# A change to a kernel

A Trainium2 kernel in Tile for eight cores. Each change is traced through the code before it is run; then its result is given, and at the end why.

## The inputs

From the reference program:

~~~python
D_MODEL = 2048
BATCH = 1
SEQ = 512
DEPTH = 1
CHUNK = 64
Q_BLOCK = 128
HEAD_DIM = 128
N_FOX_HEADS = D_MODEL // (2 * HEAD_DIM)
N_RET_HEADS = D_MODEL // (2 * HEAD_DIM)
D_FOX = N_FOX_HEADS * HEAD_DIM
D_RET = N_RET_HEADS * HEAD_DIM
D_MIX = D_FOX + D_RET
D_IN = 3 * D_FOX + N_FOX_HEADS + 4 * D_RET
N_GROUPS = 4
EXPERTS_PER_GROUP = 8
N_EXPERTS = N_GROUPS * EXPERTS_PER_GROUP
TOP_K = 2
D_EXPERT = D_MODEL // 4
MOE_BLOCK = 128
ROPE_BASE = 10000.0
EPS = 1e-6
FORGET_BIAS_INIT = 3.0
kernel_name = "hybrid_fox_retention_hmoe_adaln"
_drawn_inputs = setup_float32
def setup_float32(seed: int = 0) -> dict:
    key = jax.random.key(0)
    ks = jax.random.split(key, 20)
    L, D = DEPTH, D_MODEL
    nrm = jax.random.normal
    return {
        "x": nrm(ks[0], (BATCH, SEQ, D), jnp.float32),
        "c": nrm(ks[1], (BATCH, D), jnp.float32),
        "w_ada": nrm(ks[2], (L, D, 6 * D), jnp.float32) * D ** -0.5,
        "b_ada": 0.02 * nrm(ks[3], (L, 6 * D), jnp.float32),
        "norm1_w": 1.0 + 0.01 * nrm(ks[4], (L, D), jnp.float32),
        "w_in": nrm(ks[5], (L, D, D_IN), jnp.float32) * D ** -0.5,
        "forget_bias": FORGET_BIAS_INIT + 0.1 * nrm(ks[6], (L, N_FOX_HEADS), jnp.float32),
        "q_norm_w": 1.0 + 0.01 * nrm(ks[7], (L, HEAD_DIM), jnp.float32),
        "k_norm_w": 1.0 + 0.01 * nrm(ks[8], (L, HEAD_DIM), jnp.float32),
        "ret_norm_w": 1.0 + 0.01 * nrm(ks[9], (L, D_RET), jnp.float32),
        "w_out": nrm(ks[10], (L, D_MIX, D), jnp.float32) * D_MIX ** -0.5,
        "norm2_w": 1.0 + 0.01 * nrm(ks[11], (L, D), jnp.float32),
        "w_coarse": nrm(ks[12], (L, D, N_GROUPS), jnp.float32) * D ** -0.5,
        "b_coarse": 0.01 * nrm(ks[13], (L, N_GROUPS), jnp.float32),
        "w_fine": nrm(ks[14], (L, N_GROUPS, D, EXPERTS_PER_GROUP), jnp.float32) * D ** -0.5,
        "b_fine": 0.01 * nrm(ks[15], (L, N_GROUPS, EXPERTS_PER_GROUP), jnp.float32),
        "w1": nrm(ks[16], (L, N_EXPERTS, D, D_EXPERT), jnp.float32) * D ** -0.5,
        "w3": nrm(ks[17], (L, N_EXPERTS, D, D_EXPERT), jnp.float32) * D ** -0.5,
        "w2": nrm(ks[18], (L, N_EXPERTS, D_EXPERT, D), jnp.float32) * D_EXPERT ** -0.5,
    }
def setup_float32(seed=0):
    import zlib
    import numpy as np
    out = dict(_drawn_inputs(seed))
    spreads = {}
    factors = {'norm1_w': 4.779,
     'forget_bias': 2.883,
     'q_norm_w': 5.334,
     'k_norm_w': 4.419,
     'ret_norm_w': 3.284,
     'norm2_w': 2.886,
     'b_coarse': 3.705,
     'b_fine': 6.961}
    for name, (base, spread) in spreads.items():
        noise = np.random.default_rng([zlib.crc32(name.encode()), seed]).standard_normal(out[name].shape)
        drawn = base * np.exp(spread * noise) if base else spread * noise
        out[name] = __import__('jax').numpy.asarray(drawn.astype(out[name].dtype))
    for name, factor in factors.items():
        out[name] = (out[name] * factor).astype(out[name].dtype)
    return out
def setup_inputs():
    return {k: jnp.asarray(v).astype(jnp.bfloat16) for k, v in setup_float32(0).items()}
~~~

## The kernel

This version passes the check below.

~~~python
import numpy as np
import ml_dtypes
from contextlib import ExitStack
import concourse.bass as bass
import concourse.tile as tile
from concourse import mybir
from concourse.kernels.custom_comms.mesh import tile_mesh_allgather_device, tile_mesh_alltoall_device
F32 = mybir.dt.float32
BF = mybir.dt.bfloat16
F16 = mybir.dt.float16
AF = mybir.ActivationFunctionType
OP = mybir.AluOpType
AX = mybir.AxisListType
EPS = 1e-6
NEG = -1.0e30
GROUPS = [list(range(8))]
def input_shard_spec():
    return {}
def _consts():
    p = np.arange(128)
    c = {}
    k = np.arange(512)
    c["identb"] = np.eye(128, dtype=ml_dtypes.bfloat16)
    sel = np.zeros((12, 512), np.float32)
    for i in range(12):
        sel[i, (i % 4) * 128:(i % 4 + 1) * 128] = 1.0
    c["pack"] = np.concatenate([
        np.where(p[None, :] > p[:, None], NEG, 0.0),
        (p[:, None] < p[None, :]).astype(np.float32),
        np.broadcast_to(np.arange(1, 257, dtype=np.float32)[None, :], (128, 256)),
        -(p[:, None] <= p[None, :]).astype(np.float32)], 1).astype(ml_dtypes.bfloat16)
    c["selk"] = sel.astype(ml_dtypes.bfloat16)
    pos = np.arange(512, dtype=np.float32)
    theta = (np.float32(10000.0) ** (-np.arange(64, dtype=np.float32) / np.float32(64))).astype(np.float32)
    ang = (pos[:, None] * theta[None, :]).astype(np.float32)
    cs = np.stack([np.cos(ang), np.sin(ang)], 1).astype(np.float32)
    c["cs"] = cs.reshape(4, 128, 2, 64).transpose(1, 0, 2, 3).copy()
    lg = np.log(1.0 - 2.0 ** (-5.0 - np.arange(8)))
    d = k[None, :] - p[:, None]
    dt = np.where(d >= 0, np.exp(lg[:, None, None] * np.maximum(d, 0)) * 128.0 ** -0.5, 0.0)
    c["dt"] = dt.astype(np.float32)
    return c
def kernel(tc, ins, outs):
    nc = tc.nc
    out = outs[0]
    V, S, G, T, SY = nc.vector, nc.scalar, nc.gpsimd, nc.tensor, nc.sync
    PE = mybir.EngineType.PE
    pid = nc.partition_id()
    ds = bass.ds
    C = _consts()
    dc = {n: nc.inline_tensor(a, name="k_" + n) for n, a in C.items()}
    K = 1024
    es = ExitStack()
    with es:
        both = {mybir.EngineType.DVE, mybir.EngineType.Activation}
        keep = es.enter_context(tc.tile_pool(name="keep", bufs=1))
        big = es.enter_context(tc.tile_pool(name="big", bufs=1))
        tmp = es.enter_context(tc.tile_pool(name="tmp", bufs=2))
        ps = es.enter_context(tc.tile_pool(name="ps", bufs=8, space=bass.MemoryType.PSUM))
        es.enter_context(tc.manual_schedule(engines={PE, mybir.EngineType.SP}))
        def PS(shape, dt=F32):
            return ps.tile(shape, dt, name="psb", tag="b")
        def A(name, shape, dt, off):
            return big.tile(shape, dt, name=name, bufs=1, offset=int(off * K))
        def KP(name, shape, dt=F32):
            return keep.tile(shape, dt, name=name)
        def T2(name, shape, dt=F32):
            return tmp.tile(shape, dt, name=name, tag="t2", bufs=4)
        def T1(name, shape, dt=F16):
            return tmp.tile(shape, dt, name=name, tag="t1", bufs=6)
        epsc = KP("epsc", [128, 1])
        V.memset(epsc[:], EPS)
        def rsqrt(o, i, n):
            S.activation(o, i, AF.Ln, scale=1.0 / n, bias=epsc[:])
            S.activation(o, o, AF.Exp, scale=-0.5)
        stream = []
        def load(o, i, depth=3):
            d = SY.dma_start(o, i)
            if depth is None:
                return
            if len(stream) >= depth:
                tc.add_manual_dep(d.ins, stream[-depth].ins.name,
                                  mybir.DependencyInfo(mybir.DependencyClass.Sync, mybir.DependencyReason.DATA),
                                  reason="bounded number of loads in flight")
            stream.append(d)
        S.preload_act_table_set("natural_log_exp_and_others")
        vt = KP("vt", [128, 128], BF)
        ct = KP("ct", [128, 16], BF)
        ident = KP("ident", [128, 128], BF)
        fb = KP("fb", [128, 1], BF)
        qkr = KP("qkr", [128, 3, 128], BF)
        ba = ins["b_ada"][0].rearrange("(j c) -> j c", j=6)[:, ds(pid * 256, 256)]
        SY.dma_start(ident[:], dc["identb"][:, :])
        S.dma_start(ct[:], ins["c"][0].rearrange("(p k) -> p k", p=128))
        S.dma_start(vt[0:16, :], ins["norm1_w"][0].rearrange("(k p) -> k p", p=128))
        S.dma_start(vt[32:44, :], ba.rearrange("j (h p) -> j h p", p=128))
        S.dma_start(vt[16:32, :], ins["norm2_w"][0].rearrange("(k p) -> k p", p=128))
        wa_src = ins["w_ada"][0].rearrange("(p k) c -> p k c", k=16)
        wa = {}
        def load_ada(j, off, depth=3):
            wa[j] = A("wa%d" % j, [128, 16, 256], BF, off)
            for q in range(2):
                load(wa[j][:, q * 8:q * 8 + 8, :], wa_src[:, q * 8:q * 8 + 8, ds(pid * 256 + j * 2048, 256)], depth)
        xn = A("xn", [128, 4, 2048], BF, 0)
        x_src = ins["x"][0].rearrange("(t p) d -> p t d", p=128)
        load_ada(1, 96, 3)
        load_ada(0, 104, 3)
        for t in range(4):
            load(xn[:, t, :], x_src[:, t, :])
        win = [A("win%d" % i, [128, 16, 128], BF, 64 + 4 * i) for i in range(7)]
        wf = KP("wf", [128, 16, 8], BF)
        pack = KP("pack", [128, 640], BF)
        selk = KP("selk", [12, 512], BF)
        maskn, tri, iota, ntri = pack[:, 0:128], pack[:, 128:256], pack[:, 256:512], pack[:, 512:640]
        cst = A("cst", [128, 4, 2, 64], F32, 136)
        dtab = A("dtab", [128, 512], F32, 140)
        win_src = ins["w_in"][0].rearrange("(k p) c -> p k c", p=128)
        segs = dict(qa=0, ka=1024, va=2048, qb=3080, kb=4104, vb=5128, gb=6152)
        order = ["qa", "ka", "va", "qb", "kb", "gb", "vb"]
        for i, sname in enumerate(order):
            load(win[i][:], win_src[:, :, ds(pid * 128 + segs[sname], 128)])
            if i == 1:
                load(wf[:], win_src[:, :, 3072:3080], None)
                load(pack[:], dc["pack"][:, :], None)
                load(selk[:], dc["selk"][:, :], None)
                load(fb[:], ins["forget_bias"][0][ds(pid, 1)].partition_broadcast(128), None)
                load(qkr[:, 2, :], ins["ret_norm_w"][0][ds(pid * 128, 128)].partition_broadcast(128), None)
            if i == 0:
                load(qkr[:, 0, :], ins["q_norm_w"][0].partition_broadcast(128), None)
                load(qkr[:, 1, :], ins["k_norm_w"][0].partition_broadcast(128), None)
            if i == 3:
                load(cst[:], dc["cs"][:, :, :, :], None)
            if i == 4:
                load(dtab[:], dc["dt"][:, :, :][ds(pid, 1)].rearrange("o p q -> (o p) q"), None)
        wrb = KP("wrb", [128, 2, 36], BF)
        brow = KP("brow", [128, 36], BF)
        load_ada(4, 48)
        load(wrb[:, :, 0:4], ins["w_coarse"][0][ds(pid * 256, 256), :].rearrange("(h p) e -> p h e", p=128), None)
        load_ada(3, 56)
        for h in range(2):
            load(wrb[:, h, 4:36].rearrange("p (g e) -> p g e", g=4),
                 ins["w_fine"][0][:, ds(pid * 256 + h * 128, 128), :].rearrange("g p e -> p g e"), None)
        load(brow[:, 0:4], ins["b_coarse"][0].partition_broadcast(128), None)
        load(brow[:, 4:36], ins["b_fine"][0].rearrange("g e -> (g e)").partition_broadcast(128), None)
        load_ada(2, 112)
        load_ada(5, 120)
        wout = A("wout", [128, 16, 256], BF, 128)
        wo_src = ins["w_out"][0].rearrange("(k p) c -> p k c", p=128)
        for q in range(2):
            load(wout[:, q * 8:q * 8 + 8, :], wo_src[:, q * 8:q * 8 + 8, ds(pid * 256, 256)])
        wz = KP("wz", [128, 512], BF)
        V.memset(wz[:], 0.0)
        ones = KP("ones", [128, 128], BF)
        V.memset(ones[:], 1.0)
        nonef = KP("nonef", [128, 128])
        V.memset(nonef[:], -1.0)
        onef = KP("onef", [128, 1])
        V.memset(onef[:], 1.0)
        wts = []
        SLOT = [96, 16, 0, 64, 48, 80, 32]
        for e in range(4):
            for nm in ("w1", "w3", "w2"):
                i = len(wts)
                rows = 16 if nm != "w2" else 4
                cols = 512 if nm != "w2" else 2048
                wts.append(A("x%d" % i, [128, rows, cols], BF, SLOT[i % 7]))
        def load_w(i):
            e, nm = i // 3, ("w1", "w3", "w2")[i % 3]
            w = wts[i]
            src = ins[nm][0][ds(pid * 4 + e, 1)].rearrange("o (k p) f -> p (o k) f", p=128)
            for q in range(4):
                if nm == "w2":
                    load(w[:, :, q * 512:(q + 1) * 512], src[:, :, q * 512:(q + 1) * 512])
                else:
                    load(w[:, q * 4:(q + 1) * 4, :], src[:, q * 4:(q + 1) * 4, :])
        def warm(n):
            wp = PS([128, 512])
            for _ in range(n):
                T.matmul(wp[:], wz[:, 0:128], wz[:], start=True, stop=True)
        pv = PS([128, 64], BF)
        T.transpose(pv[:, 0:44], vt[0:44, :], ident[0:44, 0:44])
        vec = KP("vec", [128, 64])
        V.tensor_copy(vec[:, 0:44], pv[:, 0:44])
        ce = KP("ce", [128, 16])
        S.activation(ce[:], ct[:], AF.Exp, scale=-1.0)
        V.tensor_scalar(ce[:], ce[:], 1.0, None, OP.add)
        V.reciprocal(ce[:], ce[:])
        V.tensor_tensor(ce[:], ce[:], ct[:], OP.mult)
        chl = KP("chl", [128, 16, 2], BF)
        V.tensor_copy(chl[:, :, 0], ce[:])
        V.tensor_tensor(chl[:, :, 1], ce[:], chl[:, :, 0], OP.subtract)
        i16 = KP("i16", [128, 128], F16)
        V.tensor_copy(i16[:], ident[:])
        identf = KP("identf", [128, 128])
        V.tensor_copy(identf[:], ident[:])
        mods = KP("mods", [128, 6, 2])
        m2 = KP("m2", [128, 6, 2])
        def ada(js):
            pm = PS([128, 6, 2, 2])
            for a, j in enumerate(js):
                for h in range(2):
                    for k in range(16):
                        T.matmul(pm[:, a, h, :], wa[j][:, k, h * 128:(h + 1) * 128], chl[:, k, :],
                                 start=(k == 0), stop=(k == 15))
            for a, j in enumerate(js):
                V.tensor_reduce(m2[:, j, :], pm[:, a, :, :], AX.X, OP.add)
                V.tensor_tensor(mods[:, j, :], m2[:, j, :], vec[:, 32 + 2 * j:34 + 2 * j], OP.add)
        ada([1, 0])
        ev1 = KP("ev1", [128, 8, 4])
        snd1 = KP("snd1", [128, 4])
        V.tensor_copy(snd1[:], mods[:, 0:2, :].rearrange("p j h -> p (j h)"))
        tile_mesh_allgather_device(tc, ev1[:], snd1[:], "R p f -> S p R f", replica_groups=GROUPS, stream="1")
        a1 = KP("a1", [128, 8, 2])
        ssq = KP("ssq", [128, 8])
        rstd = KP("rstd", [128, 4])
        junk = A("junk", [128, 2, 2048], BF, 144)
        xh = A("xh", [128, 4, 2048], F16, 16)
        h1 = A("h1", [128, 16, 512], F16, 32)
        xo = A("xo", [128, 4, 256], BF, 160)
        xoT = KP("xoT", [128, 2, 512], BF)
        warm(8)
        xm = ExitStack()
        xm.enter_context(tc.manual_schedule(engines=both))
        for t in range(5):
            if t < 4:
                S.activation(junk[:, 0, 0:1280], xn[:, t, 0:1280], AF.Square, accum_out=ssq[:, t:t + 1])
                V.tensor_tensor_reduce(junk[:, 1, 0:768], xn[:, t, 1280:2048], xn[:, t, 1280:2048], 1.0, 0.0,
                                       OP.mult, OP.add, ssq[:, 4 + t:5 + t])
            if t > 0:
                V.tensor_scalar(xh[:, t - 1, :], xn[:, t - 1, :], rstd[:, t - 1:t], None, OP.mult)
            if t < 4:
                V.tensor_tensor(ssq[:, t:t + 1], ssq[:, t:t + 1], ssq[:, 4 + t:5 + t], OP.add)
                rsqrt(rstd[:, t:t + 1], ssq[:, t:t + 1], 2048.0)
        V.scalar_tensor_tensor(a1[:], ev1[:, :, 2:4], 1.0, vec[:, 0:16].rearrange("p (r h) -> p r h", h=2), OP.add, OP.mult)
        for t in range(4):
            G.tensor_copy(xo[:, t, :], xn[:, t, ds(pid * 256, 256)])
        for hf in range(2):
            for kk in range(8):
                px = PS([128, 2, 256], F16)
                for k in range(2):
                    for t in range(2):
                        c0 = (kk * 2 + k) * 128
                        T.transpose(px[:, k, t * 128:(t + 1) * 128], xh[:, hf * 2 + t, c0:c0 + 128], i16[:])
                for k2 in range(2):
                    k = kk * 2 + k2
                    sc, sh = a1[:, k // 2, k % 2:k % 2 + 1], ev1[:, k // 2, k % 2:k % 2 + 1]
                    o = h1[:, k, hf * 256:hf * 256 + 256]
                    if kk in (1, 4, 6):
                        S.activation(o, px[:, k2, :], AF.Identity, scale=sc, bias=sh)
                    else:
                        V.tensor_scalar(o, px[:, k2, :], sc, sh, OP.mult, OP.add)
            if hf == 0:
                warm(4)
        xm.close()
        va = KP("va", [128, 4, 128], F16)
        vb = KP("vb", [128, 4, 128], F16)
        wsg = KP("wsg", [128, 4, 128])
        qT = KP("qT", [128, 512], F16)
        kT = KP("kT", [128, 512], F16)
        qbT = KP("qbT", [128, 512], F16)
        kbT = KP("kbT", [128, 512], F16)
        wrow = KP("wrow", [128, 128])
        def seg(w, n=128):
            z = PS([128, 4, n])
            for t in range(4):
                for k in range(16):
                    T.matmul(z[:, t, :], h1[:, k, t * 128:(t + 1) * 128], w[:, k, 0:n], start=(k == 0), stop=(k == 15))
            return z
        def flip(nat, dst):
            pt = PS([128, 512], F16)
            for t in range(4):
                T.transpose(pt[:, t * 128:(t + 1) * 128], nat[:, t, :], i16[:])
            S.copy(dst, pt[:])
        def ssum(z, sname):
            sq = T2("sq_" + sname, [128, 4, 128])
            S.activation(sq[:], z[:], AF.Square)
            ss = tmp.tile([128, 4], F32, name="ss")
            V.tensor_reduce(ss[:], sq[:], AX.X, OP.add)
            rsqrt(ss[:], ss[:], 128.0)
            return ss
        def rope(z):
            co = cst[:, :, 0, :].unsqueeze(2).to_broadcast([128, 4, 2, 64])
            si = cst[:, :, 1, :].unsqueeze(2).to_broadcast([128, 4, 2, 64])
            zz = z[:].rearrange("p t (h c) -> p t h c", h=2)
            r1 = T2("r1", [128, 4, 2, 64])
            r2 = T2("r2", [128, 4, 2, 64])
            V.tensor_tensor(r1[:], zz, co, OP.mult)
            V.tensor_tensor(r2[:], zz, si, OP.mult)
            nat = T1("natr", [128, 4, 128])
            V.tensor_tensor(nat[:, :, 0:64], r1[:, :, 0, :], r2[:, :, 1, :], OP.subtract)
            V.tensor_tensor(nat[:, :, 64:128], r1[:, :, 1, :], r2[:, :, 0, :], OP.add)
            return nat
        zq = seg(win[0])
        sq_ = ssum(zq, "q")
        V.scalar_tensor_tensor(wrow[:], qkr[:, 0, :], 128.0 ** -0.5, qkr[:, 1, :], OP.mult, OP.mult)
        qn = T1("qn", [128, 4, 128])
        for t in range(4):
            V.scalar_tensor_tensor(qn[:, t, :], zq[:, t, :], sq_[:, t:t + 1], wrow[:], OP.mult, OP.mult)
        for h in range(2):
            px = PS([128, 512], BF)
            for t in range(4):
                T.transpose(px[:, t * 128:(t + 1) * 128], xo[:, t, h * 128:(h + 1) * 128], ident[:])
            S.copy(xoT[:, h, :], px[:])
        zk = seg(win[1])
        sk_ = ssum(zk, "k")
        kn = T1("kn", [128, 4, 128])
        V.tensor_tensor(kn[:], zk[:], sk_[:].unsqueeze(2).to_broadcast([128, 4, 128]), OP.mult)
        zf = seg(wf, 8)
        ntrf = KP("ntrf", [128, 128])
        V.tensor_copy(ntrf[:], ntri)
        fbf = KP("fbf", [128, 1])
        V.tensor_copy(fbf[:], fb[:])
        fz = KP("fz", [128, 4])
        V.tensor_scalar(fz[:], zf[:, :, ds(pid, 1)].rearrange("p t o -> p (t o)"), fbf[:], None, OP.add)
        na = KP("na", [128, 4])
        V.scalar_tensor_tensor(na[:], fz[:], -1.0, fz[:], OP.mult, OP.min)
        S.activation(na[:], na[:], AF.Exp)
        S.activation(na[:], na[:], AF.Ln, bias=1.0)
        lf = KP("lf", [128, 4])
        V.scalar_tensor_tensor(lf[:], fz[:], 0.0, na[:], OP.min, OP.subtract)
        flip(qn, qT[:])
        zv = seg(win[2])
        S.copy(va[:], zv[:])
        flip(kn, kT[:])
        pc = PS([128, 4])
        T.matmul(pc[:], ntrf[:], lf[:], start=True, stop=False, skip_group_check=True)
        for d in range(1, 4):
            T.matmul(pc[:, d:4], nonef[:], lf[:, 0:4 - d], start=False, stop=(d == 3), skip_group_check=True)
        n3 = KP("n3", [128, 3, 4], BF)
        cr = KP("cr", [128, 4])
        V.tensor_copy(cr[:], pc[:])
        V.tensor_copy(n3[:, 0, :], cr[:])
        V.tensor_tensor(cr[:], cr[:], n3[:, 0, :], OP.subtract)
        V.tensor_copy(n3[:, 1, :], cr[:])
        V.tensor_tensor(cr[:], cr[:], n3[:, 1, :], OP.subtract)
        V.tensor_copy(n3[:, 2, :], cr[:])
        pcT = PS([12, 128], BF)
        T.transpose(pcT[:], n3[:].rearrange("p a b -> p (a b)"), ident[:])
        cT = KP("cT", [12, 128], BF)
        V.tensor_copy(cT[:], pcT[:])
        mineF = KP("mineF", [128, 512], F16)
        mineR = KP("mineR", [128, 512], F16)
        phs = []
        def fox_scores(t):
            n = (t + 1) * 128
            sp = PS([128, 512])
            T.matmul(sp[:, 0:n], qT[:, t * 128:n], kT[:, 0:n], start=True, stop=False, skip_group_check=True)
            T.matmul(sp[:, t * 128:n], ident[:], maskn, start=False, stop=False, skip_group_check=True)
            for k in range(t + 1):
                T.matmul(sp[:, k * 128:(k + 1) * 128], selk[:, k * 128:(k + 1) * 128], cT[:],
                         start=False, stop=(k == t), skip_group_check=True)
            mx = tmp.tile([128, 1], F32, name="mx", bufs=4)
            V.tensor_reduce(mx[:], sp[:, 0:n], AX.X, OP.max, negate=True)
            ph = T1("ph", [128, 512])
            l = tmp.tile([128, 1], F32, name="l", bufs=4)
            S.activation(ph[:, 0:n], sp[:, 0:n], AF.Exp, bias=mx[:], accum_out=l[:])
            V.reciprocal(l[:], l[:])
            V.tensor_scalar(ph[:, 0:n], ph[:, 0:n], l[:], None, OP.mult)
            phs.append(ph)
        pts = {}
        def fox_T(t):
            pp = PS([128, 4, 128], F16)
            for k in range(t + 1):
                T.transpose(pp[:, k, :], phs[t][:, k * 128:(k + 1) * 128], i16[:])
            pts[t] = T1("pTt", [128, 4, 128])
            S.copy(pts[t][:, 0:t + 1, :], pp[:, 0:t + 1, :])
        def fox_PV(t):
            po = PS([128, 128])
            for k in range(t + 1):
                T.matmul(po[:], va[:, k, :], pts[t][:, k, :], start=(k == 0), stop=(k == t))
            V.tensor_copy(mineF[:, t * 128:(t + 1) * 128], po[:])
        zqb = seg(win[3])
        for t in range(4):
            fox_scores(t)
        zkb = seg(win[4])
        qbn = rope(zqb)
        for t in range(4):
            fox_T(t)
        for t in range(4):
            fox_PV(t)
        evF = A("evF", [128, 8, 512], F16, 144)
        tile_mesh_allgather_device(tc, evF[:], mineF[:], "R p f -> S p R f", replica_groups=GROUPS, stream="F")
        kbn = rope(zkb)
        flip(qbn, qbT[:])
        zg = seg(win[5])
        eg = T2("eg", [128, 4, 128])
        V.tensor_scalar(eg[:], zg[:], -1.0, 40.0, OP.mult, OP.min)
        S.activation(eg[:], eg[:], AF.Exp)
        S.activation(eg[:], eg[:], AF.Ln, bias=1.0)
        S.activation(eg[:], eg[:], AF.Exp, scale=-1.0)
        V.tensor_tensor(wsg[:], zg[:], eg[:], OP.mult)
        V.tensor_tensor(wsg[:], wsg[:], qkr[:, 2, :].unsqueeze(1).to_broadcast([128, 4, 128]), OP.mult)
        flip(kbn, kbT[:])
        PTr = A("PTr", [128, 4, 512], F16, 160)
        for k in range(4):
            st = PS([128, 512])
            n = 512 - 128 * k
            T.matmul(st[:, 0:n], kbT[:, k * 128:(k + 1) * 128], qbT[:, k * 128:512], start=True, stop=True)
            V.tensor_tensor(PTr[:, k, k * 128:512], st[:, 0:n], dtab[:, 0:n], OP.mult)
        zvb = seg(win[6])
        S.copy(vb[:], zvb[:])
        po = PS([128, 4, 128])
        for t in range(4):
            for k in range(t + 1):
                T.matmul(po[:, t, :], PTr[:, k, t * 128:(t + 1) * 128], vb[:, k, :], start=(k == 0), stop=(k == t))
        so_ = ssum(po, "o")
        ob = T1("ob", [128, 4, 128])
        for t in range(4):
            V.scalar_tensor_tensor(ob[:, t, :], po[:, t, :], so_[:, t:t + 1], wsg[:, t, :], OP.mult, OP.mult)
        ada([4, 3])
        flip(ob, mineR[:])
        evR = A("evR", [128, 8, 512], F16, 152)
        tile_mesh_allgather_device(tc, evR[:], mineR[:], "R p f -> S p R f", replica_groups=GROUPS, stream="R")
        pms = [PS([128, 512]) for _ in range(2)]
        ada([2, 5])
        for h in range(2):
            for r in range(8):
                T.matmul(pms[h][:], wout[:, r, h * 128:(h + 1) * 128], evF[:, r, :], start=(r == 0), stop=False)
        a2o = KP("a2o", [128, 2])
        V.scalar_tensor_tensor(a2o[:], mods[:, 4, :], 1.0, vec[:, ds(pid * 2 + 16, 2)], OP.add, OP.mult)
        wrp = KP("wrp", [128, 2, 36])
        wrf = KP("wrf", [128, 2, 36])
        sh2b = T2("sh2b", [128, 2, 128])
        for h in range(2):
            V.tensor_scalar(wrp[:, h, :], wrb[:, h, :], a2o[:, h:h + 1], None, OP.mult)
            V.tensor_copy(wrf[:, h, :], wrb[:, h, :])
            V.tensor_copy(sh2b[:, h, :], mods[:, 3, h:h + 1].to_broadcast([128, 128]))
        pg = PS([128, 36])
        for h in range(2):
            T.matmul(pg[:], sh2b[:, h, :], wrf[:, h, :], start=(h == 0), stop=(h == 1))
        snd3 = KP("snd3", [128, 190])
        V.tensor_copy(snd3[:, 148:154], mods[:, 3:6, :].rearrange("p j h -> p (j h)"))
        V.tensor_copy(snd3[:, 154:190], pg[:, 0:36])
        warm(2)
        for i in range(7):
            load_w(i)
        x1T = A("x1T", [128, 2, 512], F32, 136)
        sqT = A("sqT", [128, 2, 512], BF, 140)
        x1b = A("x1b", [128, 2, 512], BF, 160)
        x1s = A("x1s", [128, 4, 256], BF, 162)
        for h in range(2):
            for r in range(8):
                T.matmul(pms[h][:], wout[:, 8 + r, h * 128:(h + 1) * 128], evR[:, r, :], start=False, stop=(r == 7))
            V.scalar_tensor_tensor(x1T[:, h, :], pms[h][:], mods[:, 2, h:h + 1], xoT[:, h, :], OP.mult, OP.add)
            S.activation(sqT[:, h, :], x1T[:, h, :], AF.Square)
            V.tensor_copy(x1b[:, h, :], x1T[:, h, :])
        pl = PS([128, 4, 37])
        for h in range(2):
            for t in range(4):
                T.matmul(pl[:, t, 0:36], x1T[:, h, t * 128:(t + 1) * 128], wrp[:, h, :],
                         start=(h == 0 and t == 0), stop=(h == 1), skip_group_check=True)
        for h in range(2):
            for t in range(4):
                T.matmul(pl[:, t, 36:37], sqT[:, h, t * 128:(t + 1) * 128], ones[:, 0:1],
                         start=False, stop=(h == 1), skip_group_check=True)
        V.tensor_copy(snd3[:, 0:148], pl[:].rearrange("p a b -> p (a b)"))
        ev3 = A("ev3", [128, 8, 190], F32, 144)
        tile_mesh_allgather_device(tc, ev3[:], snd3[:], "R p f -> S p R f", replica_groups=GROUPS, stream="3")
        pxb = PS([128, 4, 256], BF)
        for t in range(4):
            for h in range(2):
                T.transpose(pxb[:, t, h * 128:(h + 1) * 128], x1b[:, h, t * 128:(t + 1) * 128], ident[:])
        S.copy(x1s[:], pxb[:])
        xall = A("xall", [128, 8, 1024], BF, 112)
        tile_mesh_allgather_device(tc, xall[:], x1s[:].rearrange("p t c -> p (t c)"), "R p f -> S p R f", replica_groups=GROUPS, stream="x")
        dyn = [PS([128, 4, 128]) for _ in range(6)]
        for d in dyn:
            V.memset(d[:], 0.0)
        dyn_i = [0]
        def DB():
            dyn_i[0] += 1
            return dyn[dyn_i[0] % 6]
        es.enter_context(tc.manual_schedule(engines=both))
        lsum = KP("lsum", [128, 148])
        V.tensor_reduce(lsum[:], ev3[:, :, 0:148].rearrange("p r f -> p f r"), AX.X, OP.add)
        bias = KP("bias", [128, 36])
        V.tensor_reduce(bias[:], ev3[:, :, 154:190].rearrange("p r f -> p f r"), AX.X, OP.add)
        V.tensor_tensor(bias[:], bias[:], brow[:], OP.add)
        ev2 = KP("ev2", [128, 8, 6])
        V.tensor_copy(ev2[:], ev3[:, :, 148:154])
        g2c = KP("g2c", [128, 8, 2])
        V.tensor_copy(g2c[:], ev2[:, :, 4:6])
        a2 = KP("a2", [128, 8, 2])
        V.scalar_tensor_tensor(a2[:], ev2[:, :, 2:4], 1.0, vec[:, 16:32].rearrange("p (r h) -> p r h", h=2), OP.add, OP.mult)
        l4 = lsum[:].rearrange("p (t f) -> p t f", t=4)
        rs2 = KP("rs2", [128, 4])
        rsqrt(rs2[:], l4[:, :, 36], 2048.0)
        lg = KP("lg", [128, 4, 36])
        for t in range(4):
            V.scalar_tensor_tensor(lg[:, t, :], l4[:, t, 0:36], rs2[:, t:t + 1], bias[:], OP.mult, OP.add)
        cm = KP("cm", [128, 4])
        V.tensor_reduce(cm[:], lg[:, :, 0:4], AX.X, OP.max)
        dcx = KP("dcx", [128, 4, 4])
        V.tensor_tensor(dcx[:], lg[:, :, 0:4], cm[:].unsqueeze(2).to_broadcast([128, 4, 4]), OP.subtract)
        gneg = KP("gneg", [128, 4, 4])
        V.tensor_scalar(gneg[:], dcx[:], 0.0, NEG, OP.is_lt, OP.mult)
        fm = KP("fm", [128, 4, 32])
        V.tensor_tensor(fm[:].rearrange("p t (g e) -> p t g e", g=4), lg[:, :, 4:36].rearrange("p t (g e) -> p t g e", g=4),
                        gneg[:].unsqueeze(3).to_broadcast([128, 4, 4, 8]), OP.add)
        t1 = KP("t1", [128, 4])
        V.tensor_reduce(t1[:], fm[:], AX.X, OP.max)
        k1 = KP("k1", [128, 4, 32])
        V.tensor_tensor(k1[:], fm[:], t1[:].unsqueeze(2).to_broadcast([128, 4, 32]), OP.is_equal)
        fm2 = KP("fm2", [128, 4, 32])
        V.scalar_tensor_tensor(fm2[:], k1[:], 2 * NEG, fm[:], OP.mult, OP.add)
        t2_ = KP("t2_", [128, 4])
        V.tensor_reduce(t2_[:], fm2[:], AX.X, OP.max)
        ecx = KP("ecx", [128, 4, 4])
        S.activation(ecx[:], dcx[:], AF.Exp)
        pgr = KP("pgr", [128, 4])
        ed = KP("ed", [128, 4])
        V.tensor_tensor(ed[:], t2_[:], t1[:], OP.subtract)
        S.activation(ed[:], ed[:], AF.Exp)
        sil = KP("sil", [128, 4])
        S.activation(sil[:], ed[:], AF.Silu)
        k2 = KP("k2", [128, 4, 32])
        V.tensor_tensor(k2[:], fm2[:], t2_[:].unsqueeze(2).to_broadcast([128, 4, 32]), OP.is_equal)
        k1o, k2o = k1[:, :, ds(pid * 4, 4)], k2[:, :, ds(pid * 4, 4)]
        sel = KP("sel", [128, 4, 4], BF)
        V.tensor_tensor(sel[:], k1o, k2o, OP.add)
        ssel = KP("ssel", [128, 4], BF)
        with nc.allow_low_precision("small whole numbers are exact in bf16"):
            V.tensor_reduce(ssel[:], sel[:].rearrange("p t e -> p e t"), AX.X, OP.add)
        warm(26)
        pp_ = PS([128, 32])
        s2 = sel[:].rearrange("p t e -> p (t e)")
        T.matmul(pp_[:, 0:16], tri, s2, start=True, stop=False, skip_group_check=True)
        for d in range(1, 4):
            T.matmul(pp_[:, 4 * d:16], ones[:], s2[:, 0:16 - 4 * d], start=False, stop=(d == 3), skip_group_check=True)
        T.matmul(pp_[:, 16:20], ones[:], ssel[:], start=True, stop=True, skip_group_check=True)
        for d in range(1, 4):
            T.matmul(pp_[:, 20 + d:24], ones[:], ssel[:, 0:4 - d], start=(d == 1), stop=(d == 3), skip_group_check=True)
        warm(8)
        pos1 = KP("pos1", [128, 4, 4])
        V.tensor_scalar(pos1[:].rearrange("p t e -> p (t e)"), pp_[:, 0:16], 1.0, None, OP.add)
        cntf = KP("cntf", [128, 8])
        V.memset(cntf[:, 4:5], 0.0)
        V.tensor_scalar(cntf[:, 0:4], pp_[:, 16:20], 1.0, 128.0, OP.max, OP.min)
        V.tensor_scalar(cntf[:, 5:8], pp_[:, 21:24], 0.0, 256.0, OP.max, OP.min)
        V.tensor_scalar(cntf[:, 7:8], cntf[:, 7:8], 128.0, None, OP.max)
        cnt = KP("cnt", [128, 8], mybir.dt.int32)
        V.tensor_copy(cnt[:], cntf[:])
        srs = KP("srs", [128, 4, 4])
        V.tensor_tensor(srs[:], sel[:], rs2[:].unsqueeze(2).to_broadcast([128, 4, 4]), OP.mult)
        nsrs = KP("nsrs", [128, 4])
        V.tensor_scalar(nsrs[:], srs[:, :, 3], -1.0, None, OP.mult)
        Gm = A("Gm", [128, 4, 4, 128], BF, 156)
        Sg = A("Sg", [128, 4, 256], BF, 152)
        ST = A("ST", [128, 2, 512], BF, 160)
        XG = A("XG", [128, 16, 4, 128], BF, 128)
        YT = A("YT", [128, 16, 384], BF, 112)
        Y = A("Y", [128, 2, 2048], BF, 144)
        for t in range(4):
            for e in range(4):
                if e == 3:
                    ga = T1("ga", [128, 128], F32)
                    S.activation(ga[:], iota[:, 0:128], AF.Abs, scale=-1.0, bias=pos1[:, t, e:e + 1])
                    S.activation(Gm[:, t, e, :], ga[:], AF.Relu, scale=nsrs[:, t:t + 1], bias=srs[:, t, e:e + 1])
                else:
                    V.tensor_scalar(Gm[:, t, e, :], iota[:, 0:128], pos1[:, t, e:e + 1], srs[:, t, e:e + 1], OP.is_equal, OP.mult)
        safe = "the vector engine clamps every value before it is stored"
        def regs(eng, a, b, lo, hi):
            return nc.values_load_multi_w_load_instructions(
                cnt[0:1, a:b], engines=[eng], min_val=lo, max_val=hi,
                skip_runtime_bounds_check_because=safe)[1]
        n_pe = regs(PE, 0, 4, 1, 128)
        s_v = regs(mybir.EngineType.DVE, 4, 7, 0, 256)
        s_s = regs(mybir.EngineType.Activation, 7, 8, 128, 256)
        RE = [T.shape_register(e) for e in range(4)]
        for e in range(4):
            T.move_shape([RE[e]], [[(1, n_pe[e])]])
        def first(k, m_, w, p_):
            for m in range(4):
                T.matmul(p_[:, m, :].shape_from_register(RE[m_]), w[:, k, m * 128:(m + 1) * 128],
                         XG[:, k, m_, :].shape_from_register(RE[m_]),
                         start=(k == 0 and m == 0), stop=(k == 15), skip_group_check=True)
        V.tensor_reduce(pgr[:], ecx[:], AX.X, OP.add)
        gd = KP("gd", [128, 4])
        V.scalar_tensor_tensor(gd[:], ed[:], 1.0, pgr[:], OP.add, OP.mult)
        V.reciprocal(gd[:], gd[:])
        V.tensor_tensor(ed[:], ed[:], gd[:], OP.mult)
        gp1 = KP("gp1", [128, 4, 4])
        u1 = KP("u1", [128, 4, 4])
        u2 = KP("u2", [128, 4, 4])
        g1p = KP("g1p", [128, 4])
        g2p = KP("g2p", [128, 4])
        V.tensor_tensor(gp1[:], pos1[:], cntf[:, 4:8].unsqueeze(1).to_broadcast([128, 4, 4]), OP.add)
        V.tensor_tensor(u1[:], k1o, gp1[:], OP.mult)
        V.tensor_tensor(u2[:], k2o, gp1[:], OP.mult)
        V.tensor_reduce(g1p[:], u1[:], AX.X, OP.add)
        V.tensor_reduce(g2p[:], u2[:], AX.X, OP.add)
        def gates(t, part):
            if part == 0:
                V.tensor_scalar(Sg[:, t, :], iota, g1p[:, t:t + 1], gd[:, t:t + 1], OP.is_equal, OP.mult)
            if part == 1:
                gbt[t] = T1("gb", [128, 256], BF)
                V.tensor_scalar(gbt[t][:], iota, g2p[:, t:t + 1], ed[:, t:t + 1], OP.is_equal, OP.mult)
            if part == 2:
                V.tensor_tensor(Sg[:, t, :], Sg[:, t, :], gbt[t][:], OP.add)
        gbt = {}
        acc0 = [dyn[4], dyn[5]]
        for k in range(18):
            if k < 16:
                px = dyn[k % 4]
                for t in range(4):
                    for e in range(4):
                        T.matmul(px[:, e, :].shape_from_register(RE[e]),
                                 xall[:, k // 2, t * 256 + (k % 2) * 128:t * 256 + (k % 2) * 128 + 128],
                                 Gm[:, t, e, :].shape_from_register(RE[e]), start=(t == 0 and e == 0), stop=(t == 3), skip_group_check=True)
                sc, sh = a2[:, k // 2, k % 2:k % 2 + 1], ev2[:, k // 2, k % 2:k % 2 + 1]
                if k % 2:
                    S.activation(XG[:, k, :, :], px[:], AF.Identity, scale=sc, bias=sh)
                else:
                    V.tensor_scalar(XG[:, k, :, :], px[:], sc, sh, OP.mult, OP.add)
                gates(k // 4, k % 4)
            if k >= 2:
                first(k - 2, 0, wts[0], acc0[0])
                first(k - 2, 0, wts[1], acc0[1])
        x1o = A("x1o", [128, 4, 256], BF, 158)
        for q in range(4):
            G.tensor_copy(x1o[:, q, :], xall[:, ds(2 * q + pid % 2, 1), ds(pid // 2 * 256, 256)].rearrange("p o c -> p (o c)"))
        g2s = g2c[:].rearrange("p r h -> p (r h)")
        Pf = A("Pf", [128, 3, 2048], F32, 80)
        Pb = A("Pb", [128, 2048], BF, 104)
        PY = [A("PY%d" % q, [128, 8, 256], BF, 32 + 4 * q) for q in range(4)]
        RY = [A("RY%d" % q, [128, 8, 256], BF, 16 + 4 * q) for q in range(4)]
        FA = [A("FA%d" % q, [128, 8, 256], BF, 128 + 4 * q) for q in range(4)]
        fin = [A("fin%d" % q, [128, 256], BF, 156 + q * 0.5) for q in range(4)]
        def hidden(e):
            if e == 0:
                pa, pb = acc0
            else:
                pa, pb = DB(), DB()
                for w, p_ in ((wts[3 * e], pa), (wts[3 * e + 1], pb)):
                    for k in range(16):
                        first(k, e, w, p_)
                        if e == 3 and k % 4 == 3 and (k < 15 or w is wts[9]):
                            warm(2)
            sa = T2("sa", [128, 4, 128])
            S.activation(sa[:], pa[:], AF.Silu)
            hid = T1("hid", [128, 4, 128], BF)
            V.tensor_tensor(hid[:], sa[:], pb[:], OP.mult)
            return hid
        def wide(e, q):
            py = DB()
            for j in range(4):
                cb = q * 4 + j
                for m in range(4):
                    T.matmul(py[:, j, :].shape_from_register(RE[e]), wts[3 * e + 2][:, m, cb * 128:(cb + 1) * 128],
                             hids[e][:, m, :].shape_from_register(RE[e]), start=(m == 0), stop=(m == 3))
            if e == 3:
                for j in range(4):
                    cb = q * 4 + j
                    S.activation(YT[:, cb, ds(s_s[0], 128)], py[:, j, :], AF.Identity, scale=g2s[:, cb:cb + 1])
            else:
                V.tensor_tensor(YT[:, q * 4:q * 4 + 4, ds(s_v[e], 128)], py[:],
                                g2s[:, q * 4:q * 4 + 4].unsqueeze(2).to_broadcast([128, 4, 128]), OP.mult)
        def turn(b, q):
            pt = PS([128, 512], BF)
            for j in range(4):
                T.transpose(pt[:, j * 128:(j + 1) * 128], YT[:, q * 4 + j, b * 128:(b + 1) * 128], ident[:])
            S.copy(Y[:, b, q * 512:(q + 1) * 512], pt[:])
        def pre(q):
            cs = slice(q * 512, q * 512 + 512)
            for t in range(4):
                pd = DB()[:].rearrange("p a b -> p (a b)")
                T.matmul(pd, ST[:, 0, t * 128:(t + 1) * 128], Y[:, 0, cs], start=True, stop=True)
                if t == 3:
                    S.copy(Pb[:, cs], pd)
                else:
                    (S.copy if t == 1 else V.tensor_copy)(Pf[:, t, cs], pd)
        def combine(q):
            cs = slice(q * 512, q * 512 + 512)
            for t in (0, 3, 1, 2):
                pd = DB()[:].rearrange("p a b -> p (a b)")
                o = PY[q][:, t * 2:t * 2 + 2, :].rearrange("p s c -> p (s c)")
                T.matmul(pd, ST[:, 1, t * 128:(t + 1) * 128], Y[:, 1, cs], start=True, stop=(t < 3))
                if t == 3:
                    T.matmul(pd, ident[:], Pb[:, cs], start=False, stop=True)
                    S.copy(o, pd)
                else:
                    V.tensor_tensor(o, pd, Pf[:, t, cs], OP.add)
            tile_mesh_alltoall_device(tc, RY[q][:], PY[q][:], "R p S f -> S p R f", replica_groups=GROUPS, stream="y%d" % q)
        def total(q):
            pf_ = PS([128, 256])
            for r in range(8):
                T.matmul(pf_[:], ident[:], RY[q][:, r, :], start=(r == 0), stop=False)
            T.matmul(pf_[:], ident[:], x1o[:, q, :], start=False, stop=True)
            V.tensor_copy(fin[q][:], pf_[:])
            tile_mesh_allgather_device(tc, FA[q][:], fin[q][:], "R p f -> S p R f", replica_groups=GROUPS, stream="f%d" % q)
            (SY if q % 2 else S).dma_start(
                out[0].rearrange("(t p) (q c) -> q p t c", p=128, q=4)[q],
                FA[q][:].rearrange("p (t h) c -> p t (h c)", t=4))
        hids = {0: hidden(0)}
        load_w(7)
        load_w(8)
        hids[1] = hidden(1)
        for q in range(4):
            wide(0, q)
        load_w(9)
        load_w(10)
        load_w(11)
        for x in range(2):
            pst = PS([128, 512], BF)
            for t in range(4):
                T.transpose(pst[:, t * 128:(t + 1) * 128], Sg[:, t, x * 128:(x + 1) * 128], ident[:])
            S.copy(ST[:, x, :], pst[:])
        for q in range(4):
            wide(1, q)
        hids[2] = hidden(2)
        for q in range(4):
            wide(2, q)
            if q > 0:
                turn(0, q - 1)
            if q > 1:
                pre(q - 2)
        turn(0, 3)
        pre(2)
        pre(3)
        hids[3] = hidden(3)
        wide(3, 0)
        warm(1)
        wide(3, 1)
        turn(1, 0)
        for q in range(4):
            if q < 2:
                wide(3, q + 2)
            if q < 3:
                turn(1, q + 1)
            combine(q)
        for q in range(4):
            total(q)
~~~

## The check

Each version is built for the chip and then run in the instruction-level simulator with its race detector on. The run must end, and the outputs must be finite and agree with the reference within bounds. A version can fail by a data race, a semaphore race, a deadlock, NaN or inf, wrong values, a read of memory that it has not written, or a refusal by the build. The simulator fills memory that was never written with NaN and refuses most reads of bytes that still belong to an earlier tile. Tile gives a tile its slot at its first write; tiles of one tag take their slots in the order in which the code first writes them, while other ready work may be reordered; a deadlock over slots is found when the kernel is built.

## Change 1, to the kernel above

~~~diff
--- before.py
+++ after.py
@@ -255,10 +255,10 @@
         va = KP("va", [128, 4, 128], F16)
         vb = KP("vb", [128, 4, 128], F16)
         wsg = KP("wsg", [128, 4, 128])
-        qT = KP("qT", [128, 512], F16)
-        kT = KP("kT", [128, 512], F16)
-        qbT = KP("qbT", [128, 512], F16)
-        kbT = KP("kbT", [128, 512], F16)
+        qT = A("qT", [128, 512], F16, 92)
+        kT = A("kT", [128, 512], F16, 93)
+        qbT = A("qbT", [128, 512], F16, 94)
+        kbT = A("kbT", [128, 512], F16, 95)
         wrow = KP("wrow", [128, 128])
         def seg(w, n=128):
             z = PS([128, 4, n])
@@ -338,8 +338,8 @@
         T.transpose(pcT[:], n3[:].rearrange("p a b -> p (a b)"), ident[:])
         cT = KP("cT", [12, 128], BF)
         V.tensor_copy(cT[:], pcT[:])
-        mineF = KP("mineF", [128, 512], F16)
-        mineR = KP("mineR", [128, 512], F16)
+        mineF = A("mineF", [128, 512], F16, 142)
+        mineR = A("mineR", [128, 512], F16, 143)
         phs = []
         def fox_scores(t):
             n = (t + 1) * 128
@@ -544,12 +544,12 @@
         V.tensor_tensor(srs[:], sel[:], rs2[:].unsqueeze(2).to_broadcast([128, 4, 4]), OP.mult)
         nsrs = KP("nsrs", [128, 4])
         V.tensor_scalar(nsrs[:], srs[:, :, 3], -1.0, None, OP.mult)
-        Gm = A("Gm", [128, 4, 4, 128], BF, 156)
-        Sg = A("Sg", [128, 4, 256], BF, 152)
-        ST = A("ST", [128, 2, 512], BF, 160)
+        Gm = A("Gm", [128, 4, 4, 128], BF, 150)
+        Sg = A("Sg", [128, 4, 256], BF, 156)
+        ST = KP("ST", [128, 2, 512], BF)
         XG = A("XG", [128, 16, 4, 128], BF, 128)
-        YT = A("YT", [128, 16, 384], BF, 112)
-        Y = A("Y", [128, 2, 2048], BF, 144)
+        YT = A("YT", [128, 16, 384], BF, 144)
+        Y = A("Y", [128, 2, 2048], BF, 156)
         for t in range(4):
             for e in range(4):
                 if e == 3:
@@ -580,6 +580,25 @@
         V.reciprocal(gd[:], gd[:])
         V.tensor_tensor(ed[:], ed[:], gd[:], OP.mult)
         gp1 = KP("gp1", [128, 4, 4])
+        flag = KP("flag", [128, 4])
+        V.tensor_reduce(flag[:, 0:1], pp_[:, 16:20], AX.X, OP.max)
+        V.tensor_scalar(flag[:, 0:1], flag[:, 0:1], 128.5, None, OP.is_gt)
+        V.tensor_scalar(flag[:, 1:2], pp_[:, 23:24], 128.0, None, OP.max)
+        V.tensor_tensor(flag[:, 1:2], flag[:, 1:2], pp_[:, 19:20], OP.add)
+        V.tensor_scalar(flag[:, 1:2], flag[:, 1:2], 256.5, None, OP.is_gt)
+        V.tensor_tensor(flag[:, 2:3], flag[:, 0:1], flag[:, 1:2], OP.max)
+        V.tensor_scalar(flag[:, 3:4], flag[:, 2:3], -1.0, 1.0, OP.mult, OP.add)
+        flagi = KP("flagi", [128, 1], mybir.dt.int32)
+        V.tensor_copy(flagi[:], flag[:, 2:3])
+        gate = KP("gate", [128, 4, 4])
+        gat2 = KP("gat2", [128, 4, 4])
+        V.tensor_tensor(gate[:], k1o, gd[:].unsqueeze(2).to_broadcast([128, 4, 4]), OP.mult)
+        V.tensor_tensor(gat2[:], k2o, ed[:].unsqueeze(2).to_broadcast([128, 4, 4]), OP.mult)
+        V.tensor_tensor(gate[:], gate[:], gat2[:], OP.add)
+        gdz = KP("gdz", [128, 4])
+        edz = KP("edz", [128, 4])
+        V.tensor_scalar(gdz[:], gd[:], flag[:, 3:4], None, OP.mult)
+        V.tensor_scalar(edz[:], ed[:], flag[:, 3:4], None, OP.mult)
         u1 = KP("u1", [128, 4, 4])
         u2 = KP("u2", [128, 4, 4])
         g1p = KP("g1p", [128, 4])
@@ -591,10 +610,10 @@
         V.tensor_reduce(g2p[:], u2[:], AX.X, OP.add)
         def gates(t, part):
             if part == 0:
-                V.tensor_scalar(Sg[:, t, :], iota, g1p[:, t:t + 1], gd[:, t:t + 1], OP.is_equal, OP.mult)
+                V.tensor_scalar(Sg[:, t, :], iota, g1p[:, t:t + 1], gdz[:, t:t + 1], OP.is_equal, OP.mult)
             if part == 1:
                 gbt[t] = T1("gb", [128, 256], BF)
-                V.tensor_scalar(gbt[t][:], iota, g2p[:, t:t + 1], ed[:, t:t + 1], OP.is_equal, OP.mult)
+                V.tensor_scalar(gbt[t][:], iota, g2p[:, t:t + 1], edz[:, t:t + 1], OP.is_equal, OP.mult)
             if part == 2:
                 V.tensor_tensor(Sg[:, t, :], Sg[:, t, :], gbt[t][:], OP.add)
         gbt = {}
@@ -616,7 +635,7 @@
             if k >= 2:
                 first(k - 2, 0, wts[0], acc0[0])
                 first(k - 2, 0, wts[1], acc0[1])
-        x1o = A("x1o", [128, 4, 256], BF, 158)
+        x1o = KP("x1o", [128, 4, 256], BF)
         for q in range(4):
             G.tensor_copy(x1o[:, q, :], xall[:, ds(2 * q + pid % 2, 1), ds(pid // 2 * 256, 256)].rearrange("p o c -> p (o c)"))
         g2s = g2c[:].rearrange("p r h -> p (r h)")
@@ -625,7 +644,7 @@
         PY = [A("PY%d" % q, [128, 8, 256], BF, 32 + 4 * q) for q in range(4)]
         RY = [A("RY%d" % q, [128, 8, 256], BF, 16 + 4 * q) for q in range(4)]
         FA = [A("FA%d" % q, [128, 8, 256], BF, 128 + 4 * q) for q in range(4)]
-        fin = [A("fin%d" % q, [128, 256], BF, 156 + q * 0.5) for q in range(4)]
+        fin = [KP("fin%d" % q, [128, 256], BF) for q in range(4)]
         def hidden(e):
             if e == 0:
                 pa, pb = acc0
@@ -681,6 +700,51 @@
                 else:
                     V.tensor_tensor(o, pd, Pf[:, t, cs], OP.add)
             tile_mesh_alltoall_device(tc, RY[q][:], PY[q][:], "R p S f -> S p R f", replica_groups=GROUPS, stream="y%d" % q)
+        def everything():
+            h2T = A("h2T", [128, 16, 512], BF, 128)
+            sw = [A("sw%d" % i, [128, 16, 128], BF, 32 + 4 * i) for i in range(2)]
+            sw2 = A("sw2", [128, 4, 512], BF, 40)
+            sh = A("shid", [128, 4, 512], BF, 44)
+            dg = [A("dg%d" % t, [128, 128], BF, 156 + 0.25 * t) for t in range(4)]
+            yt = A("yt", [128, 512], BF, 157)
+            sa = A("saf", [128, 512], F32, 158)
+            pt = PS([128, 4, 128], BF)
+            def FB():
+                return DB()[:].rearrange("p a b -> p (a b)")
+            for t in range(4):
+                V.tensor_scalar(dg[t][:], ident[:], rs2[:, t:t + 1], None, OP.mult)
+            for k in range(16):
+                px = FB()
+                for t in range(4):
+                    T.matmul(px[:, t * 128:(t + 1) * 128],
+                             xall[:, k // 2, t * 256 + (k % 2) * 128:t * 256 + (k % 2) * 128 + 128], dg[t][:], start=True, stop=True)
+                V.tensor_scalar(h2T[:, k, :], px, a2[:, k // 2, k % 2:k % 2 + 1], ev2[:, k // 2, k % 2:k % 2 + 1], OP.mult, OP.add)
+            for e in range(4):
+                def src(nm):
+                    return ins[nm][0][ds(pid * 4 + e, 1)].rearrange("o (k p) f -> p (o k) f", p=128)
+                for m in range(4):
+                    pp2 = []
+                    for i, nm in enumerate(("w1", "w3")):
+                        S.dma_start(sw[i][:], src(nm)[:, :, m * 128:(m + 1) * 128])
+                        p2 = FB()
+                        for k in range(16):
+                            T.matmul(p2, sw[i][:, k, :], h2T[:, k, :], start=(k == 0), stop=(k == 15))
+                        pp2.append(p2)
+                    S.activation(sa[:], pp2[0], AF.Silu)
+                    V.tensor_tensor(sh[:, m, :], sa[:], pp2[1], OP.mult)
+                for q in range(4):
+                    S.dma_start(sw2[:], src("w2")[:, :, q * 512:(q + 1) * 512])
+                    for j in range(4):
+                        cb = q * 4 + j
+                        p2 = FB()
+                        for m in range(4):
+                            T.matmul(p2, sw2[:, m, j * 128:(j + 1) * 128], sh[:, m, :], start=(m == 0), stop=(m == 3))
+                        S.activation(yt[:], p2, AF.Identity, scale=g2s[:, cb:cb + 1])
+                        for t in range(4):
+                            T.transpose(pt[:, t, :], yt[:, t * 128:(t + 1) * 128], ident[:])
+                        for t in range(4):
+                            o = Pb[:, cb * 128:(cb + 1) * 128] if t == 3 else Pf[:, t, cb * 128:(cb + 1) * 128]
+                            V.scalar_tensor_tensor(o, pt[:, t, :], gate[:, t, e:e + 1], o, OP.mult, OP.add)
         def total(q):
             pf_ = PS([128, 256])
             for r in range(8):
@@ -717,16 +781,18 @@
         turn(0, 3)
         pre(2)
         pre(3)
+        full = nc.values_load(flagi[0:1, 0:1], engines=(PE, mybir.EngineType.DVE, mybir.EngineType.Activation), min_val=0, max_val=1,
+                              skip_runtime_bounds_check_because="the vector engine wrote 0 or 1")
+        with tc.If(full != 0):
+            everything()
         hids[3] = hidden(3)
-        wide(3, 0)
-        warm(1)
-        wide(3, 1)
-        turn(1, 0)
-        for q in range(4):
-            if q < 2:
-                wide(3, q + 2)
-            if q < 3:
-                turn(1, q + 1)
-            combine(q)
+        for f, x in ((wide, 0), (warm, 1), (wide, 1), (turn, 0), (turn, 1), (combine, 0), (wide, 2), (combine, 1), (wide, 3), (turn, 2),
+                     (combine, 2), (turn, 3), (combine, 3)):
+            if f is wide:
+                wide(3, x)
+            elif f is turn:
+                turn(1, x)
+            else:
+                f(x)
         for q in range(4):
             total(q)
~~~

### Trace

1. The diff, hunk by hunk.
- `qT`, `kT`, `qbT`, `kbT` (1 KiB each) leave `keep` for `big` at 92, 93, 94 and 95 KiB.
- `mineF` and `mineR` (1 KiB each) go to 142 and 143.
- `Gm` moves to 150, `Sg` to 156, `YT` to 144, `Y` to 156; `ST` goes to `keep`.
- New small vector code forms `flag`, `flagi`, `gate`, `gat2`, `gdz` and `edz`, reading `pp_`.
- `gates` uses `gdz` and `edz` in place of `gd` and `ed`.
- `x1o` and `fin` go to `keep`.
- `everything()` is new, with `h2T` at 128, `sw` at 32 and 36, `sw2` at 40, `shid` at 44, `dg` at 156, `yt` at 157, `saf` at 158, and one PSUM tile `pt`.
- A `values_load` and `tc.If(full != 0)` stand before `hids[3] = hidden(3)`, and the tail is reordered.

2. Do the moved q and k tiles meet live bytes? `win[6]` ends at 64 + 24 + 4 = 92, so 92 to 96 is free of it. The next tile there is `x5`, `SLOT[5]` = 80, covering 80 to 96. It is first written by `load_w(5)`, traced after the last read of `kbT` in the `st` matmuls. The SP queue waits for PE there, and PE needs no later load to reach those matmuls. Closed.

3. Do `mineF` and `mineR` collide? `dtab` is 512 x 4 = 2 KiB, 140 to 142. `junk` starts at 144. `sqT` is 140 to 142 and `x1T` is 136 to 140. The next tile over 142 to 144 is `XG`, written in the `k` loop after the gathers that read the two tiles. Closed.

4. `Gm` covers 150 to 154. `ev3` is 8 x 190 x 4 = 6080 bytes, so it ends below 150. `evF` and `evR` were last read by the `pms` matmuls. `Sg` at 156 to 158 follows `evR` as well. `YT` is 16 x 384 x 2 = 12 KiB, 144 to 156, over `ev3` and `Gm`. Its first write is in `wide(0, 0)`, after every `Gm` matmul of the `k` loop and after the copies out of `ev3`. `Y` at 156 to 164 covers `Sg`, whose last read is the `pst` transposes, ahead of `turn(0, 0)`. `x1b` and `x1s` end with `pxb` and the `x` gather. These moves hold. They also leave `xall` at 112 to 128 untouched by `YT`, which `everything()` needs.

5. Are the flag operands legal and written? `pp_[:, 16:20]` and columns 21 to 23 come from matmuls. `flag[:, 1:2]` plus `pp_[:, 19:20]` has one PSUM input, within the PSUM page's limit of one PSUM tensor input per Vector instruction. `flag[:, 0:1]`, `[:, 1:2]` and `[:, 2:3]` are written before `flag[:, 3:4]` and `flagi`. `gd` and `ed` are final before `gate`, `gdz` and `edz`. With no overflow, `flag[:, 3:4]` is 1 and the gates are unchanged. Closed.

6. Space in `keep`: 6 KiB leaves with the four q and k tiles and `mineF`, `mineR`; `ST`, `x1o` and four `fin` tiles bring back 6 KiB. The remaining growth is small vectors, and the total cannot be formed from the page, so no sum is taken.

7. Is the new tail in order? `wide(3,0)`, `wide(3,1)`, `turn(1,0)`, `turn(1,1)`, `combine(0)`, `wide(3,2)`, `combine(1)`, `wide(3,3)`, `turn(1,2)`, `combine(2)`, `turn(1,3)`, `combine(3)`. Each `turn(1,q)` follows `wide(3,q)` and each `combine(q)` follows `turn(1,q)`. `warm` falls to `f(x)` with 1. Closed.

8. Inside `everything()`, are the 32 to 48 bytes free? `x6` (`SLOT[6]` = 32, 16 KiB) is `w1` of expert 2, read last in `hidden(2)`, before the branch. `PY` comes later, in `combine`. `x9`, `x10`, `x11` sit at 0, 64 and 48. Nothing live is hit.

9. What does `h2T` cover? It is 16 x 512 x 2 = 16 KiB at 128, so 128 to 144. `XG` is `A("XG", [128, 16, 4, 128], BF, 128)`, 16 x 4 x 128 x 2 = 16 KiB, the same bytes exactly. Is `XG` finished by then? The code after the branch is `hids[3] = hidden(3)`, which takes the `else` arm and calls `first(k, 3, w, p_)`. That multiplies by `XG[:, k, m_, :].shape_from_register(RE[m_])` with `m_` = 3, for k = 0, a middle 8 and 15, for both `wts[9]` and `wts[10]`. So 32 rounds of reads of `XG` are traced after the first write of `h2T`.

10. What orders them? A tile gets its bytes at its first write, after the tile that holds them is released, and the release depends on all accessors. The first write of `h2T` is the `V.tensor_scalar(h2T[:, 0, :], ...)` of k = 0. It needs the release of `XG`, hence the matmuls of `hidden(3)`. PE is under `manual_schedule` from the top, so those matmuls follow the PE work of `everything()`, which reads `h2T` in `T.matmul(p2, sw[i][:, k, :], h2T[:, k, :], ...)`. The `If` is also scheduled as one unit, so `hidden(3)` cannot be moved inside it on PE. `h2T` waits for `hidden(3)`, and `hidden(3)` waits for `h2T`. That is a cycle.

11. Could `full` = 0 avoid it? The branch is decided at run time, but its instructions and slot requests are traced and scheduled at build time, so the cycle exists with either value.

12. Is there a second one? `dg` (156 to 157), `yt` (157 to 158) and `saf` (158 to 160) lie in `Y`, 156 to 164. Block 0 of `Y`, 156 to 160, has been read by `pre(3)`, but the tile `Y` is one unit: `turn(1, q)` writes `Y[:, 1, ...]` and `combine` reads it after the branch. The first write of `dg[0]` precedes even `h2T` and waits for the release of `Y` in the same way. This too is a cycle.

13. PSUM in the branch: six `dyn` banks and two others rotate, and `pt` takes one of the two once earlier `PS` tiles are read. The `px` matmuls each start and stop alone over their own columns, so bits cleared by the next one cost nothing. No fault here.

14. Weighing: the two slot cycles are certain on every schedule and stand at build time, ahead of any value or race. If offsets were instead handed over without waiting, `hidden(3)` would read `XG` from bytes owned by another tile, which is the lesser possibility. The forecast is a deadlock over slots, met first at `dg` over `Y`, or at `h2T` over `XG`.

Verdict before the run: it deadlocks (chance of passing: 6 in 100).

### Result

The version deadlocked.

~~~text
concourse.bass_interp.DeadlockException: Deadlock detected!
Tile dg0_2757 (needed by I-2751, BassTileConditionalBlock from kernel.py::786) is waiting for a slot of tag 'offset=159744 bytes=256 bufs=1 align_bytes=32' of pool 'big' (bufs=1); live tiles on the bytes of that tag's free slots: Y_1657.
If tiles on the same bytes must be live at the same time, give one of them other bytes, for example with offset= or a larger ring window.
Core 0, ins I-4272, InstMatmult from kernel.py::574 deadlocked waiting for instruction I-4197, InstActivation from kernel.py::742 to complete in instruction I-4272
Core 0, ins I-4272, InstMatmult from kernel.py::574 deadlocked waiting for instruction I-2751, BassTileConditionalBlock from kernel.py::786 to start in instruction I-4272
Core 0, ins I-4272, InstMatmult from kernel.py::574 deadlocked waiting for instruction I-2818, InstMatmult from kernel.py::719 to start in instruction I-4272
Core 0, ins I-4272, InstMatmult from kernel.py::574 deadlocked waiting for instruction I-2821, InstMatmult from kernel.py::719 to start in instruction I-4272
Core 0, ins I-4273, InstMatmult from kernel.py::574 deadlocked waiting for instruction I-4197, InstActivation from kernel.py::742 to complete in instruction I-4273
Core 0, ins I-4273, InstMatmult from kernel.py::574 deadlocked waiting for instruction I-4272, InstMatm
~~~

## Trying a fix

Steps 12 and 10 found both cycles. The message's dg0_2757 at offset 159744 (156 KiB) waits for Y_1657, needed by the block I-2751. The InstMatmult I-4272, in turn, waits for I-2751. `h2T`, `dg`, `yt` and `saf` need bytes already dead: 16 to 32 and 108 to 112.

~~~diff
--- before.py
+++ after.py
@@ -702,11 +702,11 @@
             tile_mesh_alltoall_device(tc, RY[q][:], PY[q][:], "R p S f -> S p R f", replica_groups=GROUPS, stream="y%d" % q)
         def everything():
-            h2T = A("h2T", [128, 16, 512], BF, 128)
+            h2T = A("h2T", [128, 16, 512], BF, 16)
             sw = [A("sw%d" % i, [128, 16, 128], BF, 32 + 4 * i) for i in range(2)]
             sw2 = A("sw2", [128, 4, 512], BF, 40)
             sh = A("shid", [128, 4, 512], BF, 44)
-            dg = [A("dg%d" % t, [128, 128], BF, 156 + 0.25 * t) for t in range(4)]
-            yt = A("yt", [128, 512], BF, 157)
-            sa = A("saf", [128, 512], F32, 158)
+            dg = [A("dg%d" % t, [128, 128], BF, 108 + 0.25 * t) for t in range(4)]
+            yt = A("yt", [128, 512], BF, 109)
+            sa = A("saf", [128, 512], F32, 110)
             pt = PS([128, 4, 128], BF)
             def FB():
~~~

`x8` (16 to 32) is last read in `wide(2, 3)` and `x7` (96 to 112) in `hidden(2)`, both before the branch. `Pb` ends at 108, and `RY` is first written after the branch, so no slot cycle remains. `big` still ends at 164 KiB and `keep` does not grow. The risk is a fault hidden so far: the conditional block, its DMAs, or the values where `full` is 1. These look sound, so a pass is likelier. Chance of passing: 80 in 100.

The patched version was refused by the build.

~~~text
ValueError: tc.If if_I-2751: instruction I-8183 in arm block tile_context_88_test_kernel_if_I-2751_false executes on engine SP, but the condition value is only available on Activation, DVE, PE — engines without the condition value skip the If's arms entirely, so this work would never execute and anything synchronizing with it would deadlock at the join. Make the condition value available on SP (e.g. values_load(..., engines=...) or alloc_registers(..., engines=...) that include it), or move this work out of the If.
~~~

### A second try, on top of the first

The slot message is gone, so the first try removed the fault it named; another one that it hid now shows. The build refuses `if_I-2751` because I-8183, in the false arm, executes on SP. The flag is loaded for `engines=(PE, mybir.EngineType.DVE, mybir.EngineType.Activation)`, a line of the change, so SP would skip both arms. `everything()` issues nothing on `SY`, and no source line stands in a false arm. I-8183 is therefore likely work that Tile adds there to match the counts of the true arm, such as those of its `S.dma_start` loads. The repair gives SP the condition. Moving the loads would not surely remove that work, whereas adding `mybir.EngineType.SP` to the one `values_load` is the message's own remedy. The kernel has no other `tc.If`.

~~~diff
--- before.py
+++ after.py
@@ -782,5 +782,5 @@
         pre(2)
         pre(3)
-        full = nc.values_load(flagi[0:1, 0:1], engines=(PE, mybir.EngineType.DVE, mybir.EngineType.Activation), min_val=0, max_val=1,
+        full = nc.values_load(flagi[0:1, 0:1], engines=(PE, mybir.EngineType.DVE, mybir.EngineType.Activation, mybir.EngineType.SP), min_val=0, max_val=1,
                               skip_runtime_bounds_check_because="the vector engine wrote 0 or 1")
         with tc.If(full != 0):
~~~

With the flag on SP, its instruction in the false arm runs. SP is under manual scheduling, but the twelve `load_w` calls all precede the branch and only the output stores of odd `q` follow, so waiting for `flagi` closes no cycle. No bytes are added. The remaining risks are work on Pool in an arm, which the message does not name, and a fault at run time behind the refusals. A pass stays likelier. Chance of passing: 80 in 100.

The patched version passed the check.

The run confirms that the moved tiles leave no slot cycle and that SP, given the flag, may take part in the branch; neither `dg`, `yt`, `saf` nor `h2T` was moved alone, and nothing was run on a chip. The patch cures both faults for the check and keeps the whole change. The value of `full` is not printed, so the pass does not show that the arm with `everything()` was executed or that its values are right. It gives up some freedom: `RY` now waits for the release of `h2T`, and SP waits for `flagi`. That I-8183 matches counts stays a guess at its source.

## Why change 1 failed

The rule that decides the first fault is the language's slot handling, confirmed by the message: a tile gets its bytes at its first write, after every accessor of the earlier tile there, and an `If` is scheduled as one unit. Before the change there was no branch, and the next tiles over `XG` were the `FA` tiles, first written in `total`, after `hidden(3)`.

The second fault has its own rule, stated by the build: an engine without the condition value skips both arms, so every engine that has an instruction in either arm must be given the value. That includes work that no source line puts there. The kernel without the change had no `tc.If`, so no engine needed a condition.

On a chip. The build stops while the instructions are being ordered, so no program exists and nothing reaches a chip.

The trace in hindsight. Step 12 decided the first failure. Steps 9 to 11 give the pair of `h2T` and `XG`, which no message names; it stays likely, since the patched version moves it together with the named one.

Step 8 finds 32 to 48 free, and the same reading finds the bytes of the repair: 16 to 32 is free after `wide(2, 3)` and 108 to 112 after `hidden(2)`. The tiles of `everything()` need 16 + 8 + 4 + 4 + 1 + 1 + 2 = 36 KiB, which is exactly those three ranges.

The trace asks nowhere which engines take part in the branch, so it missed the refusal over SP that the slot deadlock hid.

Step 6 formed no total; the pass settles that the space in `keep` sufficed.

To carry over. When a new conditional block takes fixed-offset tiles, check for each one whether the tile already on those bytes has any access after the block, because the whole tile must be released before the block's first write. Then check that every engine with work in either arm, added work included, is given the condition value.
